# A change to a kernel

A Trainium2 kernel in raw Bass. Each change is traced through the code before it is run; then its result is given, and at the end why.

## The inputs

From the reference program:

~~~python
D_MODEL = 1024
BATCH = 1
SEQ = 256
DEPTH = 2
DN_HEADS = 8
DN_DK = 128
DN_DV = 128
DN_CONV = 4
DN_CHUNK = 64
SB_HEADS = 8
SB_DH = 64
SB_BLOCK = 128
D_FF = 3584
N_EXPERTS = 8
TOP_K = 2
MOE_BLOCK = 128
EPS = 1e-6
N_DENSE = (DEPTH + 1) // 2
N_MOE = DEPTH // 2
N_BRANCH = 2
DN_QK = DN_HEADS * DN_DK
DN_V = DN_HEADS * DN_DV
SB_W = SB_HEADS * SB_DH
_WIDTHS = (2 * DN_QK + DN_V, DN_V, DN_HEADS, DN_HEADS, SB_W, SB_W, SB_W, N_BRANCH * D_MODEL)
IN_COLS = sum(_WIDTHS)
SPLIT_AT = tuple(int(s) for s in np.cumsum(_WIDTHS)[:-1])
N_A_LAYERS = DEPTH // 2
N_B_LAYERS = DEPTH - N_A_LAYERS
D_FF_2 = 2816
RMS_EPS = 1e-6
S5_GROUP_CH = 16
S5_GROUPS = D_MODEL // S5_GROUP_CH
S5_STATE = 64
DT_MIN = 0.001
DT_MAX = 0.1
N_HEADS = 16
HEAD_DIM = D_MODEL // N_HEADS
N_KV_HEADS = 4
Q_PER_KV = N_HEADS // N_KV_HEADS
CMP_LEN = 32
CMP_STRIDE = 16
CMP_HIDDEN = 2 * HEAD_DIM
SEL_LEN = 64
SEL_TOPN = 8
WIN = 512
WIN_QB = 128
SEL_QB = 64
N_BRANCH_2 = 3
ATTN_SCALE = HEAD_DIM ** -0.5
def setup_inputs(seed=0):
    out = dict(first_inputs(seed))
    for name, value in second_inputs(seed + 1).items():
        if name != "x":
            out[name + "_2"] = value
    return out
def setup_inputs(seed=0):
    import zlib
    import numpy as np
    out = dict(_drawn_inputs(seed))
    spreads = {}
    factors = {'dn_out_norm': 4.417,
     'router_b': 4.964,
     'ffn1_norm_2': 4.886,
     'mix_norm_2': 6.028,
     'ffn2_norm_2': 5.365,
     's5_a_re_2': 64.0,
     's5_a_im_2': 2.705,
     's5_log_dt_2': 2.775,
     's5_b_re_2': 3.764,
     's5_b_im_2': 3.806,
     's5_c_re_2': 3.769,
     's5_c_im_2': 3.762,
     'kv_norm_2': 8.0,
     'k_norm_cmp_2': 36.566,
     'k_norm_slc_2': 8.0,
     'k_norm_win_2': 8.0,
     'cmp_pos_k_2': 8.0,
     'q_norm_2': 8.0,
     'cmp_pos_v_2': 8.0}
    for name, (base, spread) in spreads.items():
        noise = np.random.default_rng([zlib.crc32(name.encode()), seed]).standard_normal(out[name].shape)
        drawn = base * np.exp(spread * noise) if base else spread * noise
        out[name] = __import__('jax').numpy.asarray(drawn.astype(out[name].dtype))
    for name, factor in factors.items():
        out[name] = (out[name] * factor).astype(out[name].dtype)
    return out
~~~

## The kernel

This version passes the check below. Parts that the changes do not touch are left out, as marked.

~~~python
from contextlib import ExitStack
import concourse.bass as bass
from concourse import mybir
import numpy as np
F32 = mybir.dt.float32
U32 = mybir.dt.uint32
F32R = mybir.dt.float32r
ALU = mybir.AluOpType
ACT = mybir.ActivationFunctionType
AX = mybir.AxisListType.X
P = 128
TOK = 256
# ... lines 13 to 49 left out
UN = columns([("ada0", FIRST), ("w_in0", 30), ("up0", 6), ("w_out0", 4), ("ffn", 3 * BLK1),
# ... lines 51 to 58 left out
def program(nc, A):
    ctx = ExitStack()
    with ctx:
# ... lines 62 to 64 left out
        def sem(name):
            if name not in sems:
                sems[name] = ctx.enter_context(nc.semaphore(name))
            return sems[name]
# ... lines 69 to 75 left out
        def at(name, count, stage=0, total=None):
            return sem(name), stage * (TOTAL[name] if total is None else total) + count
# ... lines 78 to 87 left out
        with nc.sbuf_tensor("big", [P, WORK], F32) as BIG, nc.sbuf_tensor("tail", [P, 4096], F32) as TAIL:
            pass
        PARTS = sb("parts", WORK, F32R)
# ... lines 91 to 100 left out
        SM = sb("small", 1280)
# ... lines 102 to 104 left out
        def view(t, off, dims, p0=0, pn=P):
            if t is BIG and off >= WORK:
                t, off = TAIL, off - WORK
            a = t if isinstance(t, bass.AP) else t[:, :]
            row = a.ap[0][0]
            return bass.AP(tensor=a.tensor, offset=a.offset + p0 * row + off, ap=[[row, pn]] + dims)
        def con(name, width=128, extra=0, p0=0, pn=P):
            return CON[p0:p0 + pn, CC[name] + extra:CC[name] + extra + width]
        def par(name, width, extra=0, p0=0, pn=P):
            return PAR[p0:p0 + pn, PC[name] + extra:PC[name] + extra + width]
# ... lines 115 to 125 left out
        ZB, SP, VT = 0, 3072, SLOT["D"]
# ... lines 127 to 131 left out
        TC, TS, S5P, BBX, BBT, CX, PT1 = 0, 8192, 16384, 18432, 20480, 22528, 25600
        S5RAW, S5TMP = TC + 6144, TS + 6144
        VR, VI, YR, YI, YB = 25600, 26624, BBX, BBX + 1024, S5P
        def rot(k):
            return (TC + (k - 1) * 1024, TS + (k - 1) * 1024, FSB, FGB) if k else (YB, YB + 1024, FSB, FGB)
# ... lines 137 to 140 left out
        def big(off, width, p0=0, pn=P):
            if off >= WORK:
                return TAIL[p0:p0 + pn, off - WORK:off - WORK + width]
            return BIG[p0:p0 + pn, off:off + width]
# ... lines 145 to 161 left out
        for name, count in (("w_in0", 0), ("ffn", BLK1), ("w_in1", 0), ("ffn1_0", BLK2), ("ffn2_0", BLK2), ("ffn1_1", BLK2),
# ... lines 163 to 169 left out
        def turned(area, b):
            return parts(area + b % 2 * 512 + TOK, TOK)
# ... lines 172 to 213 left out
        def _(sp):
# ... lines 215 to 257 left out
            first = -(-rest // RING)
            for n in range(rest, first * RING):
# ... lines 260 to 263 left out
            with sp.Fori(first, whole) as m:
# ... lines 265 to 275 left out
        def _(pe):
# ... lines 277 to 280 left out
            def cols_unit(n, dst, kt=KT, tiles=2, src=H, rounds=0, width=TOK, src_off=0, normed=None):
                arrived(n, rounds)
                for t in range(tiles):
                    for k in range(kt):
                        if normed is not None and t == 0:
# ... lines 286 to 307 left out
            def ada_later(first, count, o, col):
                pe.wait_ge(sem("ada_weighed"), (first + count) * WEIGH_OPS)
                for n in range(count):
                    for t in range(2):
                        c = col + 2 * n + t
                        mm = pe.matmul(o[:, c:c + 1], ada_sum(first + n)[:, t * P:(t + 1) * P], ones[:, 0:1], start=True, stop=True)
# ... lines 314 to 318 left out
            def cols_split(n, dst, room, first=None):
                for t in range(2):
                    for k in range(KT):
                        if first is not None and t == 0 and k % 2 == 0:
                            pe.wait_ge(*at("h_low", k // 2 + 1, INPUTS[first]))
# ... lines 324 to 432 left out
            def stick(l):
                for h in range(HEADS):
                    p0 = 64 * (h % 2)
                    j = (h // 2) * TOK
                    q = BIG[p0:p0 + 64, SBQ + j:SBQ + j + TOK]
                    pe.matmul(bank[h][:, 0:TOK], BIG[p0:p0 + 64, SBK + j:SBK + j + P], q, start=True, stop=True)
                    mm = pe.matmul(bank[h][:, TOK:TOK + P], BIG[p0:p0 + 64, SBK + j + P:SBK + j + 2 * P],
                                   BIG[p0:p0 + 64, SBQ + j + P:SBQ + j + 2 * P], start=True, stop=True)
# ... lines 441 to 448 left out
                for h in range(HEADS):
                    s0 = SP + h * 384
                    pe.matmul(bank[h][:, 0:TOK], con("key_after"), big(s0, TOK), start=True, stop=False)
                    pe.matmul(bank[h][:, P:TOK], ones, big(s0 + TOK, P), start=False, stop=True)
                    mm = pe.matmul(bank[h][:, TOK:TOK + P], con("key_after"), big(s0 + TOK, P), start=True, stop=True)
                mm.then_inc(sem("rem_ps"), 1)
                pe.wait_ge(*at("stick_p", 1, l, 1))
                for h in range(HEADS):
                    p0 = 64 * (h % 2)
                    o = bank[h // 4][p0:p0 + 64, ((h // 2) % 2) * TOK:((h // 2) % 2 + 1) * TOK]
                    pe.matmul(o, big(VT + h * 64, 64), big(ZB + h * 384, TOK), start=True, stop=False)
                    mm = pe.matmul(bank[h // 4][p0:p0 + 64, ((h // 2) % 2) * TOK + P:((h // 2) % 2 + 1) * TOK],
# ... lines 461 to 473 left out
            def down(n, par2, first=False, rounds=0):
                arrived(n, rounds)
                for f in range(2):
                    for o in range(KT):
                        mm = pe.matmul(half(4 + o // 2, o % 2), ring[n % RING][:, (f * KT + o) * P:(f * KT + o + 1) * P],
                                       FG[:, par2 * 512 + f * TOK:par2 * 512 + (f + 1) * TOK],
                                       start=(first and f == 0 and o % 2 == 0), stop=True, skip_group_check=True)
# ... lines 481 to 484 left out
                pe.wait_ge(sem("gated"), i * 28 + (BLK1 + block - 1))
# ... lines 486 to 515 left out
                    pe.wait_ge(sem("gated"), i * 28 + (BLK1 + block + 1))
# ... lines 517 to 537 left out
                pe.wait_ge(sem("gated"), i * 28 + (BLK1 + block - 1))
# ... lines 539 to 552 left out
                    pe.wait_ge(sem("gated"), i * 28 + (BLK1 + block + 1))
# ... lines 554 to 563 left out
            def ffn_split(name, blocks, base, room):
                n, sp0, b0 = UN[name], SPLITS[name], SPLIT_BLOCKS[name]
                def step(p, i=0):
# ... lines 567 to 569 left out
                    elif which == 2 and p > 4:
# ... lines 571 to 575 left out
                            pe.wait_ge(sem("gated"), i * 2 + (base + b - 1))
                        cols_split(n + p, lambda t: half(2 * (b % 2) + which, t), room, name if p == 0 else None)
                    else:
# ... lines 579 to 585 left out
                        if p == 3 * blocks - 1:
                            if name == "ffn":
# ... lines 588 to 608 left out
            for l in range(LAYERS):
# ... lines 610 to 620 left out
                if l == 0:
                    ffn_split("ffn", BLK1, 0, ROOM)
# ... lines 623 to 684 left out
            pe.wait_ge(sem("bb"), 1)
# ... lines 686 to 774 left out
            def qhead(h, n):
                p0 = 64 * (h % 2)
                return BIG[p0:p0 + 64, QB + (h // 2) * TOK + n * P:QB + (h // 2) * TOK + (n + 1) * P]
            for n in range(NT):
                for h in range(QH):
                    g = h // 4
                    p0 = 64 * (h % 2)
                    mm = pe.matmul(bank[h % 2][:, (n * QH + h) * NCMP:(n * QH + h + 1) * NCMP], qhead(h, n),
                                   BIG[p0:p0 + 64, KC + g * NCMP:KC + (g + 1) * NCMP], start=True, stop=True)
# ... lines 784 to 792 left out
            for br in range(2):
                for h in range(QH):
                    g = h // 4
                    p0 = 64 * (h % 2)
# ... lines 797 to 800 left out
                    pe.matmul(b[:, 0:P], qhead(h, 0), BIG[p0:p0 + 64, kk:kk + P], start=True, stop=True)
                    pe.matmul(b[:, P:3 * P], qhead(h, 1), BIG[p0:p0 + 64, kk:kk + TOK], start=True, stop=True)\
# ... lines 803 to 810 left out
                    mm.then_inc(sem("pt_ps"), 1)
                pe.wait_ge(sem("pt_out"), br * 16 + 16)
                for h in range(QH):
                    g = h // 4
                    p0 = 64 * (h % 2)
                    o = bank[h // 4][p0:p0 + 64, (h // 2 % 2) * TOK:(h // 2 % 2 + 1) * TOK]
                    o1 = bank[h // 4][p0:p0 + 64, (h // 2 % 2) * TOK + P:(h // 2 % 2 + 1) * TOK]
                    pe.matmul(o, big(VN + br * 512 + g * 64, 64), big(PT + h * 384, TOK), start=True, stop=False)
                    if br == 0:
                        pe.matmul(o, BIG[0:NCMP, VC + g * 64:VC + (g + 1) * 64], big(CPT + h * TOK, TOK, 0, NCMP),
                                  start=False, stop=False)
                    mm = pe.matmul(o1, big(VN + br * 512 + 256 + g * 64, 64), big(PT + h * 384 + TOK, P), start=False, stop=True)
                mm.then_inc(sem("o_branch"), 1)
                stage_end(pe, "pe")
            for u in range(4):
                cols_unit(UN["w_o"] + u, lambda t: half(u, t), src=BIG, src_off=OB)
            norm(11, 7)
            ffn2("ffn2_1")
        @stage.vector
        def _(ve):
            def lk(ins):
                link(ve, "vector_step", ins)
            def tt(out, a, b, op):
                return ve.tensor_tensor(out, a, b, op)
            def norm_v(i, scale_off, shift, dst=None, split=None, room=ROOM):
                dst = H if dst is None else dst
                def h_low(c):
                    ve.wait_ge(*at("h_high", c + 1, INPUTS[split]))
                    if split[:4] == "w_in":
                        ve.wait_ge(*at("ba", c + 1, i // 2))
                    tt(parts(HB + c * 512, 512), H[:, c * 512:(c + 1) * 512], parts(h_high(room) + c * 512, 512).bitcast(F32),
                       ALU.subtract).then_inc(sem("h_low"), 1)
                if split is not None:
                    w_low(UN[split], SPLITS[split] + 1, room)
                if i in SUMMED:
                    ve.wait_ge(*at("norm_rs", 1, SUMMED.index(i)))
                for t in range(KT):
                    w = NSC[:, t:t + 1] if scale_off is None else par(scale_off[0], 1, scale_off[1] + t)
                    ve.scalar_tensor_tensor(dst[:, t * TOK:(t + 1) * TOK], X[:, t * TOK:(t + 1) * TOK], w, RS[:, :],
                                            ALU.mult, ALU.mult).then_inc(sem("norm_scaled" if shift else "normed"), 1)
                    if split is not None and t % 2 and t > 1:
                        h_low(t // 2 - 1)
                if split is not None:
                    h_low(3)
                    w_low(UN[split] + 1, SPLITS[split] + 2, room)
            def w_low(n, count, room, i=0):
                ve.wait_ge(sem("w_high"), i * RING + count)
                r = n % RING
                tt(ring_low[r][:, :], ring[r][:, :], parts(w_high(room, n), UNIT).bitcast(F32), ALU.subtract)\
                    .then_inc(sem("w_low"), 1)
            def ffn_split_v(name, blocks, base, room, beside=None):
                n, sp0, b0 = UN[name], SPLITS[name], SPLIT_BLOCKS[name]
                def step(p, i=0):
                    which, b = unit_role(p)
                    g = (b % 2) * 512
                    if which == 1:
                        ve.wait_ge(sem("silu"), i * 2 + (base + b + 1))
                        ve.wait_ge(sem("unit_done"), i * RING + (n + p + 1))
                        tt(FG[:, g:g + 512], FS[:, g:g + 512], bank[2 * (b % 2) + 1][:, :], ALU.mult)\
                            .then_inc(sem("gated"), 1)
                    if p + 2 < 3 * blocks:
                        w_low(n + p + 2, sp0 + p + 3, room, i)
                    if which == 1:
# ... lines 874 to 888 stand in the diff
                for p in range(5 + 6 * loop_rounds(blocks), 3 * blocks - 1):
                    step(p)
            def slots_low(i, q):
                ve.wait_ge(sem("x_high"), i * 84 + (q + 1))
                r = (MOE + q) % RING
                tt(ring_low[r][:, :], ring[r][:, :], parts(slot_at(q), UNIT).bitcast(F32), ALU.subtract).then_inc(sem("x_low"), 1)
            def slots_in_low(i, e):
                ve.wait_ge(sem("xh_high"), i * 2 + (e + 1))
                xh, xl = XHL[e % 2]
                tt(parts(xl, 1024), GATHERED[:, bass.ds(i * 2048 + e * 1024, 1024)], parts(xh, 1024).bitcast(F32), ALU.subtract)\
                    .then_inc(sem("xh_low"), 1)
            def slots_gate(i, q, block):
                g = block % 2 * 512
                ve.wait_ge(sem("silu"), i * 28 + (BLK1 + block + 1))
                ve.wait_ge(sem("unit_done"), i * 84 + (MOE + q + 1))
                tt(FG[:, g:g + TOK], FS[:, g:g + TOK], bank[block % 2][:, TOK:2 * TOK], ALU.mult).then_inc(sem("gated"), 1)
            def slots_expert_v(i, e):
                for b in range(BLK1):
                    block = BLK1 * e + b
                    q = 2 + 3 * block
                    more = e + 1 < EXPERTS or b + 1 < BLK1
                    if more:
                        slots_low(i, q + 2)
                    if b == 4 and e + 1 < EXPERTS:
                        slots_in_low(i, e + 1)
                    ve.wait_ge(sem("x_turned_high"), i * 28 + (block + 1))
                    tt(turned(FGB, b), bank[6 + b % 2][:, 0:TOK], turned(FSB, b).bitcast(F32), ALU.subtract)\
                        .then_inc(sem("x_turned_low"), 1)
                    if more:
                        if block + 2 < BLK1 * EXPERTS:
                            slots_low(i, q + 3)
                            slots_low(i, q + 4)
                        else:
                            slots_low(i, q + 3)
                        slots_gate(i, q + 1, block + 1)
                last = 4 + 3 * (BLK1 * e + BLK1 - 1) - (0 if e + 1 < EXPERTS else 2)
                ve.wait_ge(sem("unit_done"), i * 84 + (MOE + last + 1))
                for c in range(2):
                    ins = ve.tensor_scalar(GATHERED[:, bass.ds(i * 2048 + (e * 1024 + c * 512), 512)],
                                           bank[4 - e % 2 * 2 + c][:, :], 1.0, None, ALU.mult)
                ins.then_inc(sem("expert_out"), 1)
            def experts_slots_v():
                slots_in_low(0, 0)
                for q in range(4):
                    slots_low(0, q)
                slots_gate(0, 1, 0)
                with ve.Fori(0, EXPERTS // 2 - 1) as i:
                    slots_expert_v(i, 0)
                    slots_expert_v(i, 1)
                slots_expert_v(0, EXPERTS - 2)
                slots_expert_v(0, EXPERTS - 1)
            def dense_gate(i, q, block):
                g = block % 2 * 512
                ve.wait_ge(sem("silu"), i * 28 + (BLK1 + block + 1))
                ve.wait_ge(sem("unit_done"), i * 84 + (MOE + q + 1))
                tt(FG[:, g:g + 512], FS[:, g:g + 512], bank[2 * (block % 2) + 1][:, :], ALU.mult).then_inc(sem("gated"), 1)
            def dense_expert_v(i, e):
                for b in range(BLK1):
                    block = BLK1 * e + b
                    if e + 1 < EXPERTS or b + 1 < BLK1:
                        dense_gate(i, 3 + 3 * block, block + 1)
                last = 4 + 3 * (BLK1 * e + BLK1 - 1) - (0 if e + 1 < EXPERTS else 2)
                ve.wait_ge(sem("unit_done"), i * 84 + (MOE + last + 1))
                for b in range(4):
# ... lines 953 to 979 left out
            lk(ve.tensor_scalar(SM[:, RN:RN + 256], SM[:, RN:RN + 256], magic, None, ALU.subtract))
# ... lines 981 to 983 left out
            for part in (p1, p2, p3):
                lk(ve.scalar_tensor_tensor(SM[:, PH:PH + 256], SM[:, RN:RN + 256], -part, SM[:, PH:PH + 256], ALU.mult, ALU.add))
# ... lines 986 to 990 left out
            ve.wait_ge(sem("s5_trig"), 1)
            cr, ci, den, zr, zi, t1 = (SM[:, 768 + 32 * k:800 + 32 * k] for k in range(6))
# ... lines 993 to 996 left out
            lk(tt(t1, a_im, a_im, ALU.mult))
            lk(tt(den, den, t1, ALU.add))
            lk(ve.reciprocal(den, den))
            lk(tt(zr, cr, a_re, ALU.mult))
            lk(tt(t1, ci, a_im, ALU.mult))
            lk(tt(zr, zr, t1, ALU.add))
            lk(tt(zr, zr, den, ALU.mult))
            lk(tt(zi, ci, a_re, ALU.mult))
            lk(tt(t1, cr, a_im, ALU.mult))
            lk(tt(zi, zi, t1, ALU.subtract))
# ... lines 1007 to 1042 left out
            def mod_later(times, o, first, width):
                ve.wait_ge(sem("ada_summed"), times)
                lk(tt(MOD[:, first:first + width], o, par("ada_b", width, first), ALU.add))
# ... lines 1046 to 1055 left out
            def mod(l, part, t=0, w=8):
                return MOD[:, l * 48 + part * 8 + t:l * 48 + part * 8 + t + w]
            for l in range(LAYERS):
# ... lines 1059 to 1119 left out
                for c in range(16):
                    gr = bank[c // 4][:, (c % 4) * P:(c % 4 + 1) * P]
                    gc = SM[:, 80 + c:81 + c]
                    ve.tensor_scalar(big(SLOT["B"] + c * P, P), gr, gc, 0.0, ALU.subtract, ALU.min)
                    ins = ve.tensor_scalar(big(SLOT["C"] + c * P, P), gr, gc, 0.0, ALU.subtract, ALU.max)
                ins.then_inc(sem("decay_arg"), 1)
                tt(SM[:, 112:128], SM[:, 96:112], SM[:, 80:96], ALU.subtract).then_inc(sem("kd_arg"), 1)
# ... lines 1127 to 1138 left out
                ve.nop().then_inc(sem("lmat"), 1)
# ... lines 1140 to 1144 left out
                tt(view(BIG, SLOT["E"], [[P, 16], [1, P]]), view(CON, CC["ident"], [[0, 16], [1, P]]),
                   view(BIG, SLOT["E"], [[P, 16], [1, P]]), ALU.subtract)
# ... lines 1147 to 1149 left out
                tt(view(BIG, SLOT["F"], [[P, 16], [1, P]]), view(CON, CC["ident"], [[0, 16], [1, P]]),
                   view(BIG, SLOT["F"], [[P, 16], [1, P]]), ALU.subtract)
                stage_end(ve, "ve")
                for s in range(6):
                    for q in range(4):
                        ve.wait_ge(*at("level_p", 4 * s + q + 1, l, 24))
                        x = q * 512
                        tt(big(SLOT["E"] + x, 512), big(SLOT["E"] + x, 512), bank[4 + q % 2][:, :], ALU.subtract)
                        lk(tt(big(SLOT["F"] + x, 512), big(SLOT["F"] + x, 512), bank[6 + q % 2][:, :], ALU.subtract))
                        ve.nop().then_inc(sem("level_t"), 1)
# ... lines 1160 to 1173 left out
                ve.nop().then_inc(sem("vnew0"), 1)
# ... lines 1175 to 1177 left out
                ve.nop().then_inc(sem("state"), 1)
# ... lines 1179 to 1181 left out
                ve.nop().then_inc(sem("vnew1"), 1)
# ... lines 1183 to 1197 left out
                ve.nop().then_inc(sem("vt_out"), 1)
# ... lines 1199 to 1202 left out
                for h in range(HEADS):
                    ins = tt(big(ZB + h * 384, 384), big(ZB + h * 384, 384), bank[h][:, 0:384], ALU.subtract)
# ... lines 1205 to 1226 left out
                norm_v(norms, None, True, split="ffn" if l == 0 else None)
                norms += 1
                if l == 0:
                    ffn_split_v("ffn", BLK1, 0, ROOM, weigh_beside)
                    mod_later(2, bank[1][:, 0:24], 40, 24)
                    for t in range(KT):
                        x_ready(t // 2, "ffn", BLK1, 0)
# ... lines 1234 to 1244 left out
                tt(view(SM, 48, [[1, 2]]), view(SM, 17, [[8, 2]]), view(SM, 16, [[8, 2]]), ALU.subtract).then_inc(sem("route_arg"), 1)
# ... lines 1246 to 1255 left out
                for n in range(NT):
                    ve.tensor_scalar(SM[:, PLACE + 8 * n:PLACE + 8 * n + 8], con("iota", 8), SM[:, 32 + 8 * n:33 + 8 * n],
                                     None, ALU.is_equal)
                    lk(ve.tensor_scalar(SM[:, MASK + 8 * n:MASK + 8 * n + 8], con("iota", 8), SM[:, 33 + 8 * n:34 + 8 * n],
                                        None, ALU.is_equal))
                tt(SM[:, MASK:MASK + 16], SM[:, MASK:MASK + 16], SM[:, PLACE:PLACE + 16], ALU.add).then_inc(sem("masks"), 1)
                for half_e in range(2):
                    tt(view(BIG, GD + half_e * 1024, [[TOK, 4], [1, P]]), view(CON, CC["ident"], [[0, 4], [1, P]]),
                       view(SM, GATE + half_e * 4, [[1, 4], [0, P]]), ALU.mult)
                    lk(tt(view(BIG, GD + half_e * 1024 + P, [[TOK, 4], [1, P]]), view(CON, CC["ident"], [[0, 4], [1, P]]),
                          view(SM, GATE + 8 + half_e * 4, [[1, 4], [0, P]]), ALU.mult))
                    ve.nop().then_inc(sem("gate_diag"), 1)
                for half_e in range(2):
                    ve.wait_ge(sem("gate_ps"), half_e + 1)
                    ve.tensor_copy(big(GR + half_e * 1024, 512), bank[1 + 2 * half_e][:, :])
                    ve.tensor_copy(big(GR + half_e * 1024 + 512, 512), bank[2 + 2 * half_e][:, :])
                ve.memset(big(YE, 2048), 0.0)
                ve.wait_ge(sem("places"), 1)
                ve.tensor_copy(SM[:, PLACE:PLACE + 16], bank[5][:, 0:16])
                lk(ve.tensor_reduce(SM[:, COUNT:COUNT + 1], bank[5][:, 16:24], AX, ALU.max))
                ve.tensor_copy(SMU[:, 24:25], SM[:, COUNT:COUNT + 1])
                lk(ve.tensor_copy(big(SLOTS, P), bank[5][:, 128:256]))
                for e in range(EXPERTS):
                    for n in range(NT):
                        c = 8 * n + e
                        place = SM[:, PLACE + c:PLACE + c + 1]
                        ve.tensor_scalar(big(SEL + (2 * e + n) * P, P), big(SLOTS, P), place, SM[:, MASK + c:MASK + c + 1],
                                         ALU.is_equal, ALU.mult)
                        ve.tensor_scalar(big(SELG + (2 * e + n) * P, P), big(SLOTS, P), place, SM[:, GATE + c:GATE + c + 1],
                                         ALU.is_equal, ALU.mult)
                stage_end(ve, "ve")
                ve.nop().then_inc(sem("gather_low"), 2)
                with ve.Fori(0, EXPERTS // 2) as i:
                    for j in range(2):
                        ve.wait_ge(sem("gather_ps"), i * 2 + (j + 1))
                        ve.tensor_copy(GATHERED[:, bass.ds(i * 2048 + j * 1024, 512)], bank[4 + 2 * j][:, :])\
                            .then_inc(sem("gather_low"), 1)
                ve.nop().then_inc(sem("expert_out"), 2)
                stage_end(ve, "ve")
                most = ve.value_load(SMU[0:1, 24:25], min_val=0, max_val=TOK)
                with ve.If(most <= P):
                    experts_slots_v()
                with ve.Else():
                    experts_dense_v()
                stage_end(ve, "ve")
                for b in range(4):
                    ve.wait_ge(sem("scatter"), b + 1)
                    lk(tt(big(YE + b * 512, 512), big(YE + b * 512, 512), bank[b][:, :], ALU.add))
                    for t in (2 * b, 2 * b + 1):
                        ins = ve.scalar_tensor_tensor(X[:, t * TOK:(t + 1) * TOK], big(YE + t * TOK, TOK), mod(l, 5, t, 1),
                                                      X[:, t * TOK:(t + 1) * TOK], ALU.mult, ALU.add)
                    ins.then_inc(sem("x_new"), 1)
            norm_v(norms, ("final_norm", 0), False, X)
            norms += 1
            done_blocks = BLK1 * (1 + EXPERTS)
            def ffn2(name, l, last=False):
                nonlocal norms, done_blocks
                which = name[:4] + "_norm"
                room = ROOM2.get(name, ROOM)
                norm_v(norms, (which, l * 8), False, split=name, room=room)
                norms += 1
                ffn_split_v(name, BLK2, done_blocks, room, s5_matrices if name == "ffn1_0" else None)
                done_blocks += BLK2
                for b in range(4):
# ... lines 1320 to 1328 stand in the diff
                    ve.wait_ge(sem("s5_zero"), 1)
                p0 = 64 * g
                def src(i):
                    return view(BIG, S5RAW + i * 512, [[16, 32], [1, 16]], p0, 64)
                def bc(off):
                    return view(SM, off, [[1, 32], [0, 16]], p0, 64)
                def dst(off):
                    return view(BIG, off + 16 * g, [[32, 32], [1, 16]], p0, 64)
                tmp = [view(BIG, S5TMP + i * 512, [[16, 32], [1, 16]], p0, 64) for i in range(2)]
                zro, zio = 768 + 96, 768 + 128
                if p % 2 == 0:
                    tt(dst(BBX), src(0), bc(zro), ALU.mult)
                    tt(tmp[0], src(1), bc(zio), ALU.mult)
                    tt(dst(BBX + 1024), src(1), bc(zro), ALU.mult)
                    lk(tt(tmp[1], src(0), bc(zio), ALU.mult))
                    tt(dst(BBX), dst(BBX), tmp[0], ALU.subtract)
                    lk(tt(dst(BBX + 1024), dst(BBX + 1024), tmp[1], ALU.add))
                else:
                    ve.tensor_copy(dst(CX), src(2))
                    ve.tensor_scalar(dst(CX + 1024), src(2), -1.0, None, ALU.mult)
                    lk(ve.tensor_scalar(dst(CX + 2048), src(3), -1.0, None, ALU.mult))
                if p == 3:
                    ve.nop().then_inc(sem("bb"), 1)
            ffn2("ffn1_0", 0)
            norm_v(norms, ("mix_norm", 0), False)
            norms += 1
            ve.wait_ge(sem("bt_ps"), 1)
            for b in range(4):
# ... lines 1357 to 1363 stand in the diff
                                        bank[4 + k % 2][:, 0:TOK], ALU.mult, ALU.add).then_inc(sem("y_out"), 1)
            for k in range(KT):
                ve.wait_ge(sem("bu"), k + 1)
                vr, vi = VR, VI
                t1, t2 = (YR, YI) if k < 3 else rot(k - 2)[:2]
                if 0 < k < 3:
                    ve.wait_ge(sem("rotated"), k)
                if k >= 3:
                    ve.wait_ge(sem("y_ps"), k - 1)
                    ve.wait_ge(sem("scanned"), k)
                pairs = [[TOK, 4], [1, TOK]]
                c, s = view(BIG, TC + k * 1024, pairs), view(BIG, TS + k * 1024, pairs)
                re, im = view(PS, 0, [[512, 4], [1, TOK]]), view(PS, TOK, [[512, 4], [1, TOK]])
                tt(view(BIG, vr, pairs), re, c, ALU.mult)
                tt(view(BIG, t1, pairs), im, s, ALU.mult)
                tt(view(BIG, vi, pairs), im, c, ALU.mult)
                tt(view(BIG, t2, pairs), re, s, ALU.mult).then_inc(sem("bu_read"), 1)
                ve.wait_ge(sem("bu_read"), k + 1)
                lk(tt(big(vr, 1024), big(vr, 1024), big(t1, 1024), ALU.add))
                lk(tt(big(vi, 1024), big(vi, 1024), big(t2, 1024), ALU.subtract))
                if k > 1:
                    s5_out(k - 2)
                if k >= 3:
                    ve.wait_ge(sem("rotated"), k)
                for j in range(4):
                    m = view(SM, 192 + 4 * k + j, [[0, TOK]])
                    ve.tensor_tensor_scan(big(YR + j * TOK, TOK), m, big(vr + j * TOK, TOK), 0.0, ALU.mult, ALU.add)
                    ins = ve.tensor_tensor_scan(big(YI + j * TOK, TOK), m, big(vi + j * TOK, TOK), 0.0, ALU.mult, ALU.add)
                ins.then_inc(sem("scanned"), 1)
            s5_out(KT - 2)
            s5_out(KT - 1)
            stage_end(ve, "ve")
            for b in range(4):
                ve.wait_ge(sem("glu_sig"), b + 1)
                lk(tt(big(SLOT["D"] + b * 512, 512), big(SLOT["D"] + b * 512, 512), big(YB + b * 512, 512), ALU.mult))
                tt(X[:, b * 512:(b + 1) * 512], X[:, b * 512:(b + 1) * 512], big(SLOT["D"] + b * 512, 512), ALU.add)\
                    .then_inc(sem("x_new"), 1)
            ffn2("ffn2_0", 0)
            norm_v(norms, ("kv_norm", 0), False)
            norms += 1
            for u in range(6):
                ve.wait_ge(sem("unit_done"), UN["kv"] + u + 1)
                ve.tensor_copy(big(KV + u * 512, 512), bank[u][:, :])
            stage_end(ve, "ve")
            tt(big(KSQ, 512), big(KV + 4 * TOK, 512), big(KV + 4 * TOK, 512), ALU.mult)
            lk(tt(big(KSQ + 512, 512), big(KV + 8 * TOK, 512), big(KV + 8 * TOK, 512), ALU.mult))
            ve.nop().then_inc(event("kv_sq")[0], 1)
            for i, pos in enumerate(("pos_k", "pos_v")):
                for hf in range(2):
                    ins = tt(view(BIG, SRC + i * 1024 + hf * 512, [[16, 32], [1, 16]]),
                             view(BIG, KV + i * 512, [[16, 32], [1, 16]]),
                             view(PAR, PC[pos] + 16 * hf, [[0, 32], [1, 16]]), ALU.add)
            lk(ins)
            ve.nop().then_inc(event("cmp_src")[0], 1)
            ve.wait_ge(*event("kv_sum"))
            def refine(y, m, t):
                lk(tt(t, y, y, ALU.mult))
                lk(tt(t, t, m, ALU.mult))
                lk(ve.tensor_scalar(t, t, -0.5, 1.5, ALU.mult, ALU.add))
                lk(tt(y, y, t, ALU.mult))
            lk(ve.tensor_scalar(big(KSQ, 512), bank[0][:, :], 1 / 64, EPS, ALU.mult, ALU.add))
            lk(ve.tensor_scalar(big(KSQ + 512, 512), bank[1][:, :], 1 / 64, EPS, ALU.mult, ALU.add))
            ve.nop().then_inc(event("kv_ms")[0], 1)
            ve.wait_ge(*event("kv_rs"))
# ... lines 1428 to 1431 left out
            ve.nop().then_inc(event("k_normed")[0], 1)
# ... lines 1433 to 1438 left out
            ve.nop().then_inc(event("bias_tab")[0], 1)
# ... lines 1440 to 1450 left out
            ve.nop().then_inc(event("kc_sq")[0], 1)
            ve.wait_ge(*event("kc_sum"))
            lk(ve.tensor_scalar(SM[:, 192:192 + 4 * NCMP], bank[7][:, 64:64 + 4 * NCMP], 1 / 64, EPS, ALU.mult, ALU.add))
            ve.nop().then_inc(event("kc_ms")[0], 1)
# ... lines 1455 to 1473 left out
            ve.nop().then_inc(event("q_ms")[0], 1)
# ... lines 1475 to 1486 left out
            lk(tt(c3, c3, view(SM, 0, [[1, 32], [0, NCMP]]), ALU.subtract))
            ve.nop().then_inc(event("cmp_arg")[0], 1)
# ... lines 1489 to 1497 left out
            ve.nop().then_inc(event("cmp_p")[0], 1)
# ... lines 1499 to 1504 left out
            for br in range(2):
# ... lines 1506 to 1518 left out
                ve.nop().then_inc(sem("row_max"), 1)
# ... lines 1520 to 1526 left out
                ve.nop().then_inc(sem("probs"), 1)
# ... lines 1528 to 1542 left out
        def _(se):
            act = se.activation
            def lk(ins):
                link(se, "scalar_step", ins)
# ... lines 1547 to 1563 left out
                        se.wait_ge(sem("gated"), i * 2 + (base + b + 1))
# ... lines 1565 to 1572 left out
            def norm_s(i, shift=None, split=None, room=ROOM):
                if split is not None:
                    w_hi(UN[split], room)
                if i in SUMMED:
                    se.preload_act_table_set("natural_log_exp_and_others")
                    for c in range(4):
                        if i in UPDATED:
                            se.wait_ge(*at("x_new", c + 1, UPDATED.index(i)))
                        elif i == FINAL_NORM + 1:
                            se.wait_ge(*at("normed", 2 * c + 2, FINAL_NORM))
                        act(big(SQ0 + c * 512, 512), X[:, c * 512:(c + 1) * 512], ACT.Square).then_inc(sem("norm_sq"), 1)
                if split is not None:
# ... lines 1585 to 1589 left out
                for t in range(KT):
                    if shift is not None:
                        l, part = shift
                        se.wait_ge(sem("norm_scaled"), counts["scaled"] + t + 1)
                        act(H[:, t * TOK:(t + 1) * TOK], H[:, t * TOK:(t + 1) * TOK], ACT.Identity,
                            bias=MOD[:, l * 48 + part * 8 + t:l * 48 + part * 8 + t + 1]).then_inc(sem("normed"), 1)
                    if split is not None and t % 2:
# ... lines 1597 to 1599 left out
                if shift is not None:
# ... lines 1601 to 1614 left out
                se.wait_ge(sem("gated"), i * 28 + (BLK1 + block - 1))
# ... lines 1616 to 1659 left out
            se.nop().then_inc(sem("s5_trig"), 1)
            act(ADA_C[:, :], par("c", 8), ACT.Silu).then_inc(sem("c_act"), 1)
            se.wait_ge(sem("inputs"), 32)
            se.nop().then_inc(sem("evac"), 6)
            norms = 0
            for l in range(LAYERS):
# ... lines 1666 to 1711 left out
                se.nop().then_inc(sem("decay_exp"), 1)
# ... lines 1713 to 1744 left out
                norm_s(norms, (l, 3), split="ffn" if l == 0 else None)
                norms += 1
                if l == 0:
                    ffn_split_s("ffn", BLK1, 0, ROOM)
# ... lines 1749 to 1756 left out
                se.nop().then_inc(sem("gather_high"), 2)
# ... lines 1758 to 1799 left out
            for br, t0 in enumerate((4, 8)):
                for g in range(4):
                    s0 = 64 * (g % 2)
                    for d0 in (0, 64):
                        se.dma_start(BIG[d0:d0 + 64, KD + br * 1024 + g * TOK:KD + br * 1024 + (g + 1) * TOK],
                                     BIG[s0:s0 + 64, KV + (t0 + g // 2) * TOK:KV + (t0 + g // 2 + 1) * TOK]).then_inc(sem("k_dup"), 16)
# ... lines 1806 to 1826 left out
            stage_end(se, "se")
            se.wait_ge(*event("gate_logits"))
            act(big(GT, 96), bank[4][:, 0:96], ACT.Exp, scale=-1.0).then_inc(event("gate_exp")[0], 1)
            se.wait_ge(*event("q_ms"))
            lk(act(big(PT + 2048, 2048), big(PT, 2048), ACT.Ln))
            act(big(PT + 2048, 2048), big(PT + 2048, 2048), ACT.Exp, scale=-0.5).then_inc(event("q_rs")[0], 1)
            stage_end(se, "se")
            se.wait_ge(*event("cmp_arg"))
            act(big(CP, 2 * QH * NCMP), big(CP, 2 * QH * NCMP), ACT.Exp).then_inc(event("cmp_exp")[0], 1)
            stage_end(se, "se")
            stage_end(se, "se")
            for br in range(2):
                se.wait_ge(sem("row_max"), br + 1)
                for h in range(QH):
                    for n in range(NT):
                        r = big(LG + h * 384 + n * P, P * (n + 1))
                        ins = act(r, r, ACT.Exp, bias=SM[:, 32 + n * 16 + h:33 + n * 16 + h],
                                  accum_out=SM[:, 64 + n * 16 + h:65 + n * 16 + h])
                lk(ins)
                se.nop().then_inc(sem("row_exp"), 1)
                stage_end(se, "se")
            ffn2("ffn2_1")
        @stage.gpsimd
        def _(po):
            def lk(ins):
                link(po, "pool_step", ins)
            po.memset(EPSB[:, 0:1], EPS)
            po.memset(EPSB[:, 1:2], float(-0.5 * np.log(P))).then_inc(sem("eps_set"), 1)
            def ada_load(n):
                s, w, _ = ada_slot(n)
                po.dma_start(w, A["wall"][FIRST + n]).then_inc(sem(f"ada_loaded{s}"), 16)
            for n in range(MIX_UNITS):
                if n < 2:
                    po.wait_ge(sem("unit_done"), FIRST)
                else:
                    po.wait_ge(sem("ada_weighed"), (n if n > 9 else n - 1) * WEIGH_OPS)
                ada_load(n)
            for l in range(LAYERS):
                stage_end(po, "po")
                stage_end(po, "po")
                stage_end(po, "po")
                for s in range(6):
                    if s >= 2:
                        po.wait_ge(*at("level_u", 4 * (s - 1), l, 24))
                    for q in range(4):
                        po.tensor_tensor(view(BIG, LTS[s % 2] + q * 512, [[P, 4], [1, P]]), view(BIG, SLOT["C"] + q * 512, [[P, 4], [1, P]]),
                                         view(CON, CC["level"] + (s + 1) * P, [[0, 4], [1, P]]), ALU.mult).then_inc(sem("level_mask"), 1)
                stage_end(po, "po")
                stage_end(po, "po")
                stage_end(po, "po")
                stage_end(po, "po")
                if l == 0:
                    for n in range(MIX_UNITS, LATER):
                        if n < MIX_UNITS + 4:
                            po.wait_ge(*at("x_new", 4, UPDATED.index(1)))
                        else:
                            po.wait_ge(sem("ada_weighed"), (n - 3) * WEIGH_OPS)
                        ada_load(n)
            stage_end(po, "po")
            stage_end(po, "po")
            stage_end(po, "po")
            po.wait_ge(*at("x_new", 4, UPDATED.index(FINAL_NORM)))
            for i, name in enumerate(("b_re", "b_im", "c_re", "c_im")):
                po.dma_start(big(S5RAW + i * 512, 512), A[name]).then_inc(sem("s5_here"), 16)
# ... lines 1891 to 1921 stand in the diff
                to = rot(k)
                po.tensor_tensor(big(to[0], 1024), c, big(YR, 1024), ALU.mult)
                po.tensor_tensor(big(to[1], 1024), s, big(YI, 1024), ALU.mult)
                if k:
                    po.wait_ge(sem("y_ps"), k)
                po.tensor_tensor(big(to[2], 1024), s, big(YR, 1024), ALU.mult)
                lk(po.tensor_tensor(big(to[3], 1024), c, big(YI, 1024), ALU.mult))
                po.nop().then_inc(sem("rotated"), 1)
            stage_end(po, "po")
            for i, name in enumerate(("w1_k", "w1_v")):
                po.dma_start(big(W1 + i * 4096, 4096), A[name]).then_inc(sem("w1_here"), 16)
            stage_end(po, "po")
            stage_end(po, "po")
            stage_end(po, "po")
            stage_end(po, "po")
            stage_end(po, "po")
            stage_end(po, "po")
            stage_end(po, "po")
            stage_end(po, "po")
def laid_out(inputs):
    a = {k: np.asarray(v) for k, v in inputs.items()}
    def cols(w, kt=KT, tiles=2):
        k, n = w.shape
        return w.reshape(kt, P, n // (tiles * P), tiles * P).transpose(2, 1, 0, 3).reshape(-1, P, UNIT)
    def rows(w):
        return w.reshape(w.shape[0] // 256, 2, P, D).transpose(0, 2, 1, 3).reshape(-1, P, UNIT)
    def swiglu(w1, w3, w2):
        u1, u3, u2 = cols(w1), cols(w3), rows(w2)
        n = len(u1)
        out = [u1[0], u3[0]]
        for b in range(1, n):
            out += [u1[b], u3[b], u2[b - 1]]
        return out + [u2[n - 1]]
    wall = np.empty((NUNITS, P, UNIT), np.float32)
    at = 0
    def put(units):
        nonlocal at
        for u in units:
            wall[at] = u
            at += 1
    b0, b1 = 3072 + D, 3072 + D + 16
    for l in range(LAYERS):
        put(cols(a["ada_w"][l]))
    for l in range(LAYERS):
        w = a["w_in"][l]
        put(cols(np.concatenate([w[:, :b0], w[:, b1:]], 1)))
        put(cols(a["w_up_dn"][l]))
        put(cols(a["w_up_sb"][l], 4, 4))
        put(cols(a["w_out"][l]))
        if l == 0:
            put(swiglu(a["ffn_w1"][0], a["ffn_w3"][0], a["ffn_w2"][0]))
        else:
            for e in range(EXPERTS):
                put(swiglu(a["moe_w1"][0, e], a["moe_w3"][0, e], a["moe_w2"][0, e]))
    def ffn2(i, l):
        w = a[f"ffn{i}_w_in_2"][l]
        put(swiglu(w[:, :FF2], w[:, FF2:], a[f"ffn{i}_w_out_2"][l]))
    ffn2(1, 0)
    put(cols(a["s5_w_glu_2"][0]))
    ffn2(2, 0)
    put(cols(a["w_kv_2"]))
    ffn2(1, 1)
    put(cols(a["w_qg_2"][0][:, :D]))
# ... lines 1985 to 2029 left out
    def first(w):
        return np.ascontiguousarray(twice(w.transpose(1, 0, 2).reshape(64, -1)))
    return {
# ... lines 2033 to 2036 left out
        "w1_k": first(a["cmp_k_w1_2"]), "w1_v": first(a["cmp_v_w1_2"]),
# ... lines 2038 to 2084 left out
~~~

## The check

Each version is built for the chip and then run in the instruction-level simulator with its race detector on. The run must end, and the outputs must be finite and agree with the reference within bounds. A version can fail by a data race, a semaphore race, a deadlock, NaN or inf, wrong values, a read of memory that it has not written, or a refusal by the build. The simulator fills memory that was never written with NaN and refuses most reads of bytes that still belong to an earlier tile. The race detector takes semaphore waits and drains, with what follows from them, as order. Queue order serves between TensorE's matmuls and transposes, except in the row-tile case below; on another engine it does not order a compute instruction's write after an earlier compute instruction's read, whatever the distance. It also counts as data races, when nothing orders them, two engines on one PSUM bank and 32-partition quadrant, reads included; two matmuls from different row tiles of one tiling mode into one bank and quadrant; and two Pool instructions in which different Q7 cores both read or both write the same 16 partitions, the cores being counted from each operand's start partition. A wait on an engine's compute instruction covers its earlier compute instructions. Most reads of SBUF or PSUM bytes last written under another tensor's name are refused, padding included.

## Change 1, to the kernel above

~~~diff
--- before.py
+++ after.py
@@ -874,15 +874,13 @@
                         ve.wait_ge(sem("g_high"), i * 2 + (b0 + b + 1))
                         tt(parts(FGB + g, 512), FG[:, g:g + 512], parts(FSB + g, 512).bitcast(F32), ALU.subtract)\
                             .then_inc(sem("g_low"), 1)
-                if name == "ffn":
+                if beside is not None:
                     for p in range(3 * blocks - 1):
                         step(p)
                         beside(p)
                     return
                 for p in range(5):
                     step(p)
-                    if beside is not None:
-                        beside(p)
                 with ve.Fori(0, loop_rounds(blocks)) as i:
                     for p in range(5, 11):
                         step(p, i)
@@ -1320,9 +1318,40 @@
                     x_ready(b, name, BLK2, 1 + ("ffn1_0", "ffn2_0", "ffn1_1", "ffn2_1").index(name))
                     ve.scalar_tensor_tensor(X[:, b * 512:(b + 1) * 512], bank[4 + b][:, :], 0.5, X[:, b * 512:(b + 1) * 512],
                                             ALU.mult, ALU.add).then_inc(sem("result" if last else "x_new"), 1)
+            def s5_double(k, pairs, first=0, phases=(0, 1, 2)):
+                n = 2 ** k
+                def table(area, c):
+                    return view(BIG, area + first * TOK + c, [[TOK, pairs], [1, n]])
+                cw = view(SM, 512 + 32 * k + first, [[1, pairs], [0, n]])
+                sw = view(SM, 256 + 32 * k + first, [[1, pairs], [0, n]])
+                t1 = view(BIG, PT1, [[n, pairs], [1, n]])
+                if 0 in phases:
+                    tt(table(TC, n), table(TC, 0), cw, ALU.mult)
+                    lk(tt(table(TS, n), table(TS, 0), cw, ALU.mult))
+                if 1 in phases:
+                    lk(tt(t1, table(TS, 0), sw, ALU.mult))
+                    lk(tt(table(TC, n), table(TC, n), t1, ALU.subtract))
+                if 2 in phases:
+                    lk(tt(t1, table(TC, 0), sw, ALU.mult))
+                    lk(tt(table(TS, n), table(TS, n), t1, ALU.add))
+            def s5_tables(p):
+                if p == 4:
+                    ve.memset(view(BIG, TC, [[TOK, 32], [1, 1]]), 1.0)
+                    lk(ve.memset(view(BIG, TS, [[TOK, 32], [1, 1]]), 0.0))
+                    for k in range(2):
+                        s5_double(k, 32)
+                elif p < 8:
+                    s5_double(p - 3, 32)
+                elif p < 29:
+                    for part in (2 * p - 16, 2 * p - 15):
+                        piece, phase = divmod(part, 3)
+                        k = 5 if piece < 2 else 6 if piece < 6 else 7
+                        pairs = 512 >> k
+                        s5_double(k, pairs, (piece - (0, 2, 6)[k - 5]) * pairs, (phase,))
             def s5_matrices(p):
                 g = p // 2
                 if p > 3:
+                    s5_tables(p)
                     return
                 if p == 0:
                     ve.wait_ge(sem("s5_here"), 64)
@@ -1357,7 +1386,6 @@
                 ins = ve.tensor_copy(big(BBT + b * 512, 512), bank[(0, 1, 4, 5)[b]][:, :])
             lk(ins)
             ve.nop().then_inc(sem("bt"), 1)
-            ve.wait_ge(sem("tables"), 1)
             def s5_out(k):
                 ve.wait_ge(sem("y_ps"), k + 1)
                 ve.scalar_tensor_tensor(big(YB + k * TOK, TOK), H[:, k * TOK:(k + 1) * TOK], par("s5_d", 1, k),
@@ -1891,31 +1919,6 @@
             po.memset(big(BBX, 2048), 0.0)
             lk(po.memset(big(CX, 3072), 0.0))
             po.nop().then_inc(sem("s5_zero"), 1)
-            po.wait_ge(sem("s5_trig"), 1)
-            for q in range(4):
-                c0, s0 = TC + q * 2048, TS + q * 2048
-                if q == 3:
-                    po.wait_ge(sem("bb"), 1)
-                po.memset(view(BIG, c0, [[TOK, 8], [1, 1]]), 1.0)
-                lk(po.memset(view(BIG, s0, [[TOK, 8], [1, 1]]), 0.0))
-                for k in range(8):
-                    n = 2 ** k
-                    for p0 in range(0, n, 64):
-                        w = min(n, 64)
-                        def old(b):
-                            return view(BIG, b + p0, [[TOK, 8], [1, w]])
-                        def new(b):
-                            return view(BIG, b + n + p0, [[TOK, 8], [1, w]])
-                        cw = view(SM, 512 + 32 * k + 8 * q, [[1, 8], [0, w]])
-                        sw = view(SM, 256 + 32 * k + 8 * q, [[1, 8], [0, w]])
-                        t1 = view(BIG, PT1, [[w, 8], [1, w]])
-                        po.tensor_tensor(new(c0), old(c0), cw, ALU.mult)
-                        po.tensor_tensor(new(s0), old(s0), cw, ALU.mult)
-                        lk(po.tensor_tensor(t1, old(s0), sw, ALU.mult))
-                        lk(po.tensor_tensor(new(c0), new(c0), t1, ALU.subtract))
-                        lk(po.tensor_tensor(t1, old(c0), sw, ALU.mult))
-                        lk(po.tensor_tensor(new(s0), new(s0), t1, ALU.add))
-            po.nop().then_inc(sem("tables"), 1)
             for k in range(KT):
                 po.wait_ge(sem("scanned"), k + 1)
                 c, s = big(TC + k * 1024, 1024), big(TS + k * 1024, 1024)
~~~

### Trace

1. Hunks in order.
- `ffn_split_v`: the test `name == "ffn"` becomes `beside is not None`. "ffn1_0" now runs steps 0..3*blocks-2 unrolled on Vector, with `beside(p)` after each; the `beside` call in the five-step prologue goes.
- `s5_double` and `s5_tables` are new on Vector: they write BIG at TC (0..8192), TS (8192..16384) and PT1 (25600 on), and read SM 256..768. `s5_matrices` calls `s5_tables` for p > 3.
- Vector loses `ve.wait_ge(sem("tables"), 1)`.
- Pool loses the table build, its waits on `s5_trig` and `bb`, and the increment of `tables`.

2. Does unrolling change any semaphore target? Blocks for ffn1_0 is 2816/256 = 11, so p runs 0..31. The old form was 0..4, then a `Fori` over p = 5..10 with `i`, then a tail to 31. In the loop the waits were `i * 2 + (base + b + 1)` and `i * RING + (n + p + 1)`. One round is six units and two blocks; taking the ring as six, trip i = 1 at p = 5 has the targets of p = 11 with i = 0. The parity `b % 2` and the slot `(n + p + 2) % RING` repeat at that period. `w_low` at p uses `sp0 + p + 3`, guarded by `p + 2 < 33`; the last p, 31, is excluded as before. Increments per step are the same in number, so an engine that still loops sees the same counts. The definition of `loop_rounds` is left out, but the unrolled range covers the same steps whatever it returns.

3. Which calls pass a `beside`? "ffn" passes `weigh_beside` and keeps its path; `ffn2` passes `s5_matrices` only for "ffn1_0"; the rest pass None and skip the early return. Every call gets p = 0..31, and `lk` is never traced inside a `Fori`, so a statically counted link stays static.

4. Is the table complete? p = 4 writes column 0 of 32 pairs (1.0 and 0.0), then k = 0 and 1. p = 5, 6, 7 give k = 2, 3, 4, reaching 32 columns. p = 8 runs parts 0 and 1; p = 28 runs parts 40 and 41: 42 parts, 14 pieces of three phases. Pieces 0, 1: k = 5, 16 pairs, `first` 0, 16. Pieces 2..5: k = 6, 8 pairs, `first` 0..24. Pieces 6..13: k = 7, 4 pairs, `first` 0..28. Each k covers all 32 pairs before the next begins, and k = 7 fills columns 128..255. p = 28 precedes 31, so nothing is left unwritten.

5. Is the arithmetic that of the removed code? Phase 0 gives TC·cw and TS·cw in the new columns; phase 1 subtracts TS·sw from TC; phase 2 adds TC·sw to TS. The old columns are not altered between phases. SM indices `512 + 32*k + first` and `256 + 32*k + first` equal the old ones with 8q replaced by `first`. Values match.

6. Same-engine hazards. The Trainium skill's VectorE page warns that the pipeline drain does not make a read after write safe without a wait. In phase 0 only the TS product is linked, but a wait on it covers the TC product before it. Phase 1 links the write of t1, then the subtract that reads it; phase 2 rewrites t1 only after that linked read. A split between p and p + 1 leaves a linked instruction last. The first memset is covered by the link on the second. The body of `link` is left out; its use throughout for dependent Vector chains is as such a wait.

7. Size of t1: n·pairs is 512 for k = 4 (16·32), k = 5 (32·16), k = 6 (64·8) and k = 7 (128·4). So it spans 25600..26112, the old w·8 = 512 extent. No new bytes are touched there.

8. Does p = 4 overwrite live inputs? S5RAW is 6144..8192 and S5TMP starts at 14336, inside TC and TS. They are read at p = 0..3. p = 2 ends with a linked add; p = 3 ends with `lk(ve.tensor_scalar(dst(CX + 2048)...` which covers the copies of `src(2)`. The table memset comes after that wait, so the write after read is ordered. The old split at q = 3 with `bb` served exactly this across engines.

9. Could another engine still use BIG 0..16384 or PT1 when Vector begins? Vector passes `ve.wait_ge(sem("s5_here"), 64)` at p = 0; those DMAs were issued by Pool after `po.wait_ge(*at("x_new", 4, ...))`. Vector thus inherits every order Pool had before its tables, except `s5_trig`. The FFN's rooms in PARTS are partly unseen, but Pool was free to write these same ranges during ffn1_0, so the new writes start no earlier relative to them.

10. Inputs in SM: `ve.wait_ge(sem("s5_trig"), 1)` stands early in the Vector stream, before `cr, ci` are read, so the sines and cosines are ordered there. Later Vector writers of 256..768 in the printed text do not appear before the tables.

11. Removed waits. Vector's `tables` wait guarded c, s and VR (which is PT1); all are now written by Vector with links before. Pool reads TC and TS after `po.wait_ge(sem("scanned"), k + 1)`, incremented by a later Vector scan, so the tables are covered. The same wait puts Pool's first write to YB after them too. Pool's `s5_zero` increment remains. `bb` still has PE's wait. A waiter of `tables` in an omitted line cannot be seen; none is printed.

12. Deadlock? The added code has no cross-engine wait, and Pool loses some. Vector only runs slower beside the FFN; no reverse wait on the tables exists.

13. Operand rules: all table operands are fp32 in SBUF from partition 0, so two inputs share a quadrant. Zero-step scalar broadcasts read one element repeatedly, and outputs are disjoint from the old columns. Rows stride 256 and end at 8192 and 16384, within the tensor.

14. Weighing: no fault is found. The riskiest access is the p = 4 memset over S5RAW and S5TMP, closed by the link that ends p = 3, with Pool's later table reads closed by `scanned`. What remains uncertain is the unprinted `link` and any hidden user of `tables`. The forecast is that the version passes.

Verdict before the run: it passes the check (chance of passing: 88 in 100).

### Result

The version passed the check. It also gave the right result on a Trainium2 chip.

## Why change 1 passed

A near version failed with a data race:

~~~text
RaceCondition: Single-core race (core 0)
READ(parts) without proper synchronization with prior op WRITE(big) which is DVE instruction #1953, but this READ is only synchronized with DVE instructions through #1951.
Prior Instruction I-19176 : DVE TensorTensor out=[dt.float32@big_set+25600:[[28160, 128], [1, 1024]]] in=[dt.float32@big_set+8192:[[28160, 128], [256, 32], [1, 32]], dt.float32@small_set+416:[[1280, 128], [1, 32], [0, 32]]] op=AluOpType.mult  update:S[vector_step]++1
[cut]
~~~

From that version to this one:

~~~diff
--- before.py
+++ after.py
@@ -1344,7 +1344,9 @@
                     s5_double(p - 3, 32)
                 elif p < 29:
-                    piece, phase = divmod(p - 8, 3)
-                    k, first = ((5, 0), (6, 0), (6, 16), (7, 0), (7, 8), (7, 16), (7, 24))[piece]
-                    s5_double(k, 1024 >> k, first, (phase,))
+                    for part in (2 * p - 16, 2 * p - 15):
+                        piece, phase = divmod(part, 3)
+                        k = 5 if piece < 2 else 6 if piece < 6 else 7
+                        pairs = 512 >> k
+                        s5_double(k, pairs, (piece - (0, 2, 6)[k - 5]) * pairs, (phase,))
             def s5_matrices(p):
                 g = p // 2
~~~

The easiest place to break is the scratch `t1 = view(BIG, PT1, [[n, pairs], [1, n]])`. Its bytes lie in `big`, which the FFN's live buffers under the name `parts` also use. The line that keeps it small is `pairs = 512 >> k`: n·pairs is 512 for k = 5, 6 and 7, and k = 4 gives 16·32 = 512. So t1 ends at 26112, the extent of the removed Pool scratch (at most 8·64).

The near version passed `1024 >> k`, which makes t1 1024 wide, 25600 to 26624. The message's write is exactly that: `big_set+25600` with `[1, 1024]`, inputs `big_set+8192` (TS) and `small_set+416` = 256 + 32·5, so k = 5, phase 1. Some engine reads `parts` while ordered only through Vector instruction 1951, and the write is 1953. The read is not named; likely it is an FFN buffer in 26112 to 26624, since the version with the scratch halved, which also splits the pieces differently over the steps, showed no race.

The table values hold because 42 parts in 21 steps still visit every pair. The later hazards close through `lk` on Vector and the `scanned` wait on Pool. The deciding rule, that a read needs synchronization with an earlier write of the same bytes, also under another tensor's name, comes from the message.

The trace in hindsight. The forecast was right. Step 7 decided it: t1 spans 25600..26112, "the old w·8 = 512 extent". Step 9 supports it, since Pool's scratch used those same bytes during ffn1_0. One sentence is false as written: step 3's "Every call gets p = 0..31" holds for "ffn1_0" only, since "ffn" has 3584/256 = 14 blocks and runs p = 0..40, and the calls that pass None still loop; the verdict does not rest on it. The recount agrees: 14 pieces and 42 parts over p = 8..28, `first` reaching 24 at k = 6 and 28 at k = 7, and 6144..8192 for S5RAW. Steps 6 and 11 left open the body of `link` and a hidden waiter on `tables`; step 2 took the ring as six. The pass shows no race or hang from any of them in this run. The layout of the FFN rooms is left out, so step 7 could show that no new bytes are touched, but not who owns the bytes above 26112.

To carry over. When work moves to another engine beside a phase that shares its memory under another name, compute the scratch extent for every loop size and compare it with the extent the old code used there.
